# Start-up split work shared between engines, norm factors broadcast by matmul without a diagonal tile, and a new step order for the interleaved attention plan

A Trainium2 kernel in Tile, reviewed for correctness before it was run.

## The reference

~~~python
import math
import jax, jax.numpy as jnp
from jax import lax
import numpy as np
D_MODEL = 1024
BATCH = 1
SEQ = 256
DEPTH = 1
DEC_BATCH = 8
DEC_SEQ = 8
PAST_LEN = 1024
PAGE_SIZE = 128
HEAD_DIM = 64
N_HEADS_MOBA = 8
N_HEADS_SB = 8
W_MOBA = N_HEADS_MOBA * HEAD_DIM
W_SB = N_HEADS_SB * HEAD_DIM
MOBA_BLOCK = 256
MOBA_TOPK = 3
Q_BLOCK = 128
ROPE_THETA = 10000.0
D_FF = ((8 * D_MODEL // 3 + 255) // 256) * 256
RMS_EPS = 1e-6
D_IN = 3 * W_MOBA + 3 * W_SB + 2 * D_MODEL
kernel_name = 'hybrid_moba_stickbreaking_decode_step'
def rms_norm(x, g):
    xf = x.astype(jnp.float32)
    y = xf * lax.rsqrt(jnp.mean(xf * xf, axis=-1, keepdims=True) + RMS_EPS)
    return (y * g.astype(jnp.float32)).astype(x.dtype)
def rope(x, pos):
    half = HEAD_DIM // 2
    inv = ROPE_THETA ** (-jnp.arange(half, dtype=jnp.float32) / half)
    ang = pos.astype(jnp.float32)[:, None] * inv[None, :]
    cos = jnp.cos(ang)[None, :, None, :]
    sin = jnp.sin(ang)[None, :, None, :]
    xf = x.astype(jnp.float32)
    x1, x2 = xf[..., :half], xf[..., half:]
    out = jnp.concatenate([x1 * cos - x2 * sin, x2 * cos + x1 * sin], axis=-1)
    return out.astype(x.dtype)
def moba_block(q, k, v, q_pos):
    H, L, d = k.shape
    qc = q.shape[1]
    nb = L // MOBA_BLOCK
    kb = k.reshape(H, nb, MOBA_BLOCK, d)
    vb = v.reshape(H, nb, MOBA_BLOCK, d)
    k_mean = jnp.mean(kb.astype(jnp.float32), axis=2)
    cur = q_pos // MOBA_BLOCK
    gate = jnp.einsum('hqd,hnd->hqn', q.astype(jnp.float32), k_mean)
    full_past = jnp.arange(nb, dtype=jnp.int32)[None, :] < cur[:, None]
    gate = jnp.where(full_past[None], gate, -jnp.inf)
    n_sel = min(MOBA_TOPK, nb)
    _, top = lax.top_k(gate, n_sel)
    top_ok = top < cur[None, :, None]
    own = jnp.broadcast_to(cur[None, :, None], (H, qc, 1))
    sel = jnp.concatenate([top, own], axis=-1)
    sel_ok = jnp.concatenate([top_ok, jnp.ones((H, qc, 1), dtype=bool)], axis=-1)
    h_idx = jnp.arange(H)[:, None, None]
    k_sel = kb[h_idx, sel]
    v_sel = vb[h_idx, sel]
    s = jnp.einsum('hqd,hqnkd->hqnk', q, k_sel).astype(jnp.float32) / math.sqrt(d)
    k_pos = sel[..., None] * MOBA_BLOCK + jnp.arange(MOBA_BLOCK, dtype=jnp.int32)
    mask = sel_ok[..., None] & (k_pos <= q_pos[None, :, None, None])
    s = jnp.where(mask, s, -jnp.inf)
    p = jax.nn.softmax(s.reshape(H, qc, -1), axis=-1).reshape(s.shape)
    return jnp.einsum('hqnk,hqnkd->hqd', p.astype(v.dtype), v_sel)
def stick_breaking_block(q, k, v, q_pos):
    L = k.shape[1]
    z = jnp.einsum('hqd,hkd->hqk', q, k).astype(jnp.float32) / math.sqrt(HEAD_DIM)
    past = jnp.arange(L, dtype=jnp.int32)[None, :] < q_pos[:, None]
    log_keep = jnp.where(past[None], jax.nn.log_sigmoid(-z), 0.0)
    tail = lax.cumsum(log_keep, axis=2, reverse=True) - log_keep
    a = jnp.where(past[None], jnp.exp(jax.nn.log_sigmoid(z) + tail), 0.0)
    return jnp.einsum('hqk,hkd->hqd', a.astype(v.dtype), v)
def sweep_query_blocks(fn, q, k, v, q_start):
    B, H, T, d = q.shape
    qc = math.gcd(T, Q_BLOCK)
    nc = T // qc
    qb = q.reshape(B, H, nc, qc, d).transpose(0, 2, 1, 3, 4).reshape(B * nc, H, qc, d)
    idx = jnp.arange(B * nc, dtype=jnp.int32)
    def step(args):
        q_blk, i = args
        b, c = i // nc, i % nc
        q_pos = q_start + c * qc + jnp.arange(qc, dtype=jnp.int32)
        return fn(q_blk, k[b], v[b], q_pos)
    out = lax.map(step, (qb, idx))
    return out.reshape(B, nc, H, qc, d).transpose(0, 2, 1, 3, 4).reshape(B, H, T, d)
def gather_pages(cache, page_table):
    g = cache[page_table]
    nb, npg, ps, h, d = g.shape
    return g.reshape(nb, npg * ps, h, d)
def decoder_layer(x, pos_start, past, w):
    (g_mix, w_in, w_branch_moba, w_branch_sb, w_out,
     g_ffn, w_ffn_gate, w_ffn_up, w_ffn_down) = w
    B, T, _ = x.shape
    h = rms_norm(x, g_mix)
    proj = jnp.einsum('btd,de->bte', h, w_in)
    cuts = [W_MOBA, 2 * W_MOBA, 3 * W_MOBA, 3 * W_MOBA + W_SB,
            3 * W_MOBA + 2 * W_SB, 3 * W_MOBA + 3 * W_SB, 3 * W_MOBA + 3 * W_SB + D_MODEL]
    qa, ka, va, qs, ks, vs, ga, gs = jnp.split(proj, cuts, axis=-1)
    pos = pos_start + jnp.arange(T, dtype=jnp.int32)
    qa = rope(qa.reshape(B, T, N_HEADS_MOBA, HEAD_DIM), pos)
    ka = rope(ka.reshape(B, T, N_HEADS_MOBA, HEAD_DIM), pos)
    va = va.reshape(B, T, N_HEADS_MOBA, HEAD_DIM)
    qs = qs.reshape(B, T, N_HEADS_SB, HEAD_DIM)
    ks = ks.reshape(B, T, N_HEADS_SB, HEAD_DIM)
    vs = vs.reshape(B, T, N_HEADS_SB, HEAD_DIM)
    new_rows = (ka, va, ks, vs)
    if past is None:
        full = new_rows
    else:
        full = tuple(jnp.concatenate([p.astype(n.dtype), n], axis=1) for p, n in zip(past, new_rows))
    bhtd = lambda t: t.transpose(0, 2, 1, 3)
    ka_f, va_f, ks_f, vs_f = (bhtd(t) for t in full)
    L = ka_f.shape[2]
    pad = (-L) % MOBA_BLOCK
    ka_f = jnp.pad(ka_f, ((0, 0), (0, 0), (0, pad), (0, 0)))
    va_f = jnp.pad(va_f, ((0, 0), (0, 0), (0, pad), (0, 0)))
    o_a = sweep_query_blocks(moba_block, bhtd(qa), ka_f, va_f, pos_start)
    o_s = sweep_query_blocks(stick_breaking_block, bhtd(qs), ks_f, vs_f, pos_start)
    o_a = o_a.transpose(0, 2, 1, 3).reshape(B, T, W_MOBA)
    o_s = o_s.transpose(0, 2, 1, 3).reshape(B, T, W_SB)
    merged = (jax.nn.sigmoid(ga) * jnp.einsum('btw,wd->btd', o_a, w_branch_moba)
              + jax.nn.sigmoid(gs) * jnp.einsum('btw,wd->btd', o_s, w_branch_sb))
    x = x + jnp.einsum('btd,de->bte', merged, w_out)
    h2 = rms_norm(x, g_ffn)
    ff = jax.nn.silu(jnp.einsum('btd,df->btf', h2, w_ffn_gate)) * jnp.einsum('btd,df->btf', h2, w_ffn_up)
    x = x + jnp.einsum('btf,fd->btd', ff, w_ffn_down)
    return x, new_rows
def setup_inputs(seed: int = 0) -> dict:
    key = jax.random.key(seed)
    ks = jax.random.split(key, 20)
    n_pages = PAST_LEN // PAGE_SIZE
    n_used = DEC_BATCH * n_pages
    n_pool = n_used + n_used // 4
    f32 = jnp.float32
    def nrm(k, shape, scale):
        return jax.random.normal(k, shape, f32) * scale
    cshape_a = (DEPTH, n_pool, PAGE_SIZE, N_HEADS_MOBA, HEAD_DIM)
    cshape_s = (DEPTH, n_pool, PAGE_SIZE, N_HEADS_SB, HEAD_DIM)
    page_table = jax.random.permutation(ks[6], n_pool)[:n_used].reshape(DEC_BATCH, n_pages).astype(jnp.int32)
    return {
        'x_prompt': nrm(ks[0], (BATCH, SEQ, D_MODEL), 1.0),
        'x_sample': nrm(ks[1], (DEC_BATCH, DEC_SEQ, D_MODEL), 1.0),
        'cache_moba_k': nrm(ks[2], cshape_a, 1.0),
        'cache_moba_v': nrm(ks[3], cshape_a, 1.0),
        'cache_sb_k': nrm(ks[4], cshape_s, 1.0),
        'cache_sb_v': nrm(ks[5], cshape_s, 1.0),
        'page_table': page_table,
        'g_mix': 1.0 + nrm(ks[7], (DEPTH, D_MODEL), 0.02),
        'w_in': nrm(ks[8], (DEPTH, D_MODEL, D_IN), D_MODEL ** -0.5),
        'w_branch_moba': nrm(ks[9], (DEPTH, W_MOBA, D_MODEL), W_MOBA ** -0.5),
        'w_branch_sb': nrm(ks[10], (DEPTH, W_SB, D_MODEL), W_SB ** -0.5),
        'w_out': nrm(ks[11], (DEPTH, D_MODEL, D_MODEL), D_MODEL ** -0.5),
        'g_ffn': 1.0 + nrm(ks[12], (DEPTH, D_MODEL), 0.02),
        'w_ffn_gate': nrm(ks[13], (DEPTH, D_MODEL, D_FF), D_MODEL ** -0.5),
        'w_ffn_up': nrm(ks[14], (DEPTH, D_MODEL, D_FF), D_MODEL ** -0.5),
        'w_ffn_down': nrm(ks[15], (DEPTH, D_FF, D_MODEL), D_FF ** -0.5),
        'g_final': 1.0 + nrm(ks[16], (D_MODEL,), 0.02),
    }
def reference(x_prompt, x_sample, cache_moba_k, cache_moba_v, cache_sb_k, cache_sb_v,
              page_table, g_mix, w_in, w_branch_moba, w_branch_sb, w_out,
              g_ffn, w_ffn_gate, w_ffn_up, w_ffn_down, g_final):
    past_len = page_table.shape[1] * PAGE_SIZE
    xp, xs = x_prompt, x_sample
    rows_p = ([], [], [], [])
    rows_s = ([], [], [], [])
    for l in range(DEPTH):
        w = (g_mix[l], w_in[l], w_branch_moba[l], w_branch_sb[l], w_out[l],
             g_ffn[l], w_ffn_gate[l], w_ffn_up[l], w_ffn_down[l])
        xp, new_p = decoder_layer(xp, 0, None, w)
        past = (gather_pages(cache_moba_k[l], page_table), gather_pages(cache_moba_v[l], page_table),
                gather_pages(cache_sb_k[l], page_table), gather_pages(cache_sb_v[l], page_table))
        xs, new_s = decoder_layer(xs, past_len, past, w)
        for acc, r in zip(rows_p, new_p):
            acc.append(r)
        for acc, r in zip(rows_s, new_s):
            acc.append(r)
    y_prompt = rms_norm(xp, g_final)
    y_sample = rms_norm(xs, g_final)
    return (y_prompt, y_sample,
            jnp.stack(rows_p[0]), jnp.stack(rows_p[1]), jnp.stack(rows_p[2]), jnp.stack(rows_p[3]),
            jnp.stack(rows_s[0]), jnp.stack(rows_s[1]), jnp.stack(rows_s[2]), jnp.stack(rows_s[3]))
_drawn_inputs = setup_inputs
def setup_inputs(seed=0):
    import zlib
    import numpy as np
    out = dict(_drawn_inputs(seed))
    spreads = {}
    factors = {'g_mix': 2.86, 'g_ffn': 4.052, 'g_final': 2.861}
    for name, (base, spread) in spreads.items():
        noise = np.random.default_rng([zlib.crc32(name.encode()), seed]).standard_normal(out[name].shape)
        drawn = base * np.exp(spread * noise) if base else spread * noise
        out[name] = __import__('jax').numpy.asarray(drawn.astype(out[name].dtype))
    for name, factor in factors.items():
        out[name] = (out[name] * factor).astype(out[name].dtype)
    return out
~~~

## The kernel before

This version passed the check below.

Parts that the change does not touch are left out, as marked.

~~~python
import numpy as np
import concourse.bass as bass
import concourse.tile as tile
from concourse import mybir
F32 = mybir.dt.float32
F32R = mybir.dt.float32r
I32 = mybir.dt.int32
AF = mybir.ActivationFunctionType
ALU = mybir.AluOpType
AX = mybir.AxisListType
PSUM = bass.MemoryType.PSUM
P = 128
D = 1024
KD = 8
NP_ = 256
NS = 64
T = NP_ + NS
DEC_B, DEC_S = 8, 8
H, HD = 8, 64
HP = H // 2
FF = 2816
KF = FF // P
N_PAGES, PAGE = 8, 128
PAST = N_PAGES * PAGE
OWN = DEC_S
NCOL = OWN + PAST
EPS = 1e-6
NEG = -1e30
SCALE = 0.125
SB, TB, OB, DB = 2, 3, 1, 2
RB = 6
PACE = 2
FIRST = "wcwcwcc"
ORDERED = {mybir.EngineType.PE, mybir.EngineType.Pool, mybir.EngineType.SP}
STARTED = ORDERED | {mybir.EngineType.DVE, mybir.EngineType.Activation}
WR, WB = 3, 3
NORM = 3
GROUPS = (2, 2, 2, 2), (8,), (8,)
WARM, KEEP = 10, 6
NSMALL = 24 + 2 * OWN + 4 + 1
NINT = 2 + DEC_B * N_PAGES + 2 * DEC_B
FB = 7
ORDER = (
    "ddddddddsdsddsasdddpaaaddesdsdaapaegadddasdpsepggapaadpddsps"
    "pegddppdsaggagpsapeggapaagpesspgpsadggddsaaagedgaaged"
)
def r32(ap):
    return ap.bitcast(F32)
class Loads:
    def __init__(self, needs, parts, split):
        self.parts, self.split = parts, split
        self.todo = [load for need in needs for load in need]
        self.raw, self.got = [], {"w": [], "c": []}
        self.begun, self.used = {"w": 0, "c": 0}, {"w": 0, "c": 0}
        self.ready = 0
    def begin(self, kinds, tile=None):
        for c in kinds:
            i = [kind for kind, _ in self.todo].index(c)
            load = self.todo.pop(i)[1]
            (self.raw if c == "w" else self.got["c"]).append(tile or load())
            self.begun[c] += 1
    def split_one(self, cols=slice(None)):
        if not cols.start:
            self.got["w"].append(self.parts())
        self.split(*(t[:, cols] for t in (*self.got["w"][-1], self.raw[0])))
        if not cols.stop:
            self.raw.pop(0)
            self.ready += 1
    def feed(self):
        while self.raw and self.ready - self.used["w"] < WB:
            self.split_one()
        left, held, begun = [], set(), 0
        for kind, load in self.todo:
# ... lines 74 to 77 left out
            if free and kind not in held:
                tile = load()
                (self.raw if kind == "w" else self.got["c"]).append(tile)
                self.begun[kind] += 1
                begun += kind == "c"
# ... lines 83 to 86 left out
    def take(self, kind):
        self.used[kind] += 1
        return self.got[kind].pop(0)
class Plan:
    def __init__(self, loads, **streams):
        self.loads = loads
        self.steps = {name[0]: (gen, next(gen)) for name, gen in streams.items()}
        self.done = set()
    def run(self):
        for c in ORDER:
# ... lines 97 to 99 left out
            self.done.add(mark)
            self.loads.feed()
            if step:
                self.steps[c] = gen, step
        assert not self.steps
class Net:
    def __init__(self, nc, tc, I, O):
        self.nc, self.tc, self.I, self.O = nc, tc, I, O
        self.n = 0
    def uid(self, s):
        self.n += 1
        return f"{s}_{self.n}"
    def split(self, hi, lo, raw):
        self.nc.scalar.activation(hi, raw, AF.Copy)
        self.nc.vector.tensor_tensor(lo, raw, r32(hi), ALU.subtract)
    def load_weights(self, src, n):
        raw = self.wpool.tile([P, 1024], F32, name=self.uid("wr"), tag="wr", bufs=WR)
        self.nc.sync.dma_start(raw[:, :n], src)
        return raw
    def weight_parts(self):
        return [self.wpool.tile([P, 1024], F32R, name=self.uid(tag), tag=tag, bufs=WB) for tag in ("wh", "wl")]
    def weights(self, src, shape):
        n = int(np.prod(shape))
        if self.loads.got["w"]:
            hi, lo = self.loads.take("w")
        else:
            raw = self.load_weights(src, n)
            hi, lo = self.weight_parts()
            self.split(hi[:, :n], lo[:, :n], raw[:, :n])
        if len(shape) == 2:
            return [t[:, :n].rearrange("p (a b) -> p a b", a=shape[0]) for t in (hi, lo)]
        return [t[:, :n].rearrange("p (a b c) -> p a b c", a=shape[0], b=shape[1]) for t in (hi, lo)]
    def acc(self, ps, pairs, first=True, last=True, groups=None):
        nc = self.nc
        todo = []
        for n in groups or [1] * len(pairs):
            g, pairs = pairs[:n], pairs[n:]
            todo += [(wh, x) for (wh, _), xs in g for x in xs] + [(wl, xh) for (_, wl), (xh, _) in g]
        for i, (w, x) in enumerate(todo):
            nc.tensor.matmul(ps, w, x, start=first and i == 0, stop=last and i == len(todo) - 1)
    def dense_ps(self, cols=T):
        self.turn = not self.turn
        tag, bufs = ("t", TB) if self.wide and self.turn else ("d", DB)
        return self.pp.tile([P, cols], F32, name=self.uid("dps"), tag=tag, bufs=bufs)
    def page_rows(self):
        ints = self.small[:, NSMALL:].bitcast(I32)
        nk = DEC_B * N_PAGES
        self.pidx = ints[:, 0:2]
# ... lines 148 to 150 left out
        for h in range(2):
            nc.gpsimd.tensor_scalar(self.idx_v[:, h], self.idx_v[:, h], 32, h, op0=ALU.mult, op1=ALU.add)
            nc.gpsimd.tensor_tensor(self.idx_v[:, h], self.idx_v[:, h], pidx[:, 1:2].to_broadcast([P, DEC_B]), ALU.add)
    def constants2(self):
        nc, I, c = self.nc, self.I, self.cpool
        self.ident = c.tile([P, P], F32, name="ident")
        self.ones = c.tile([P, P], F32, name="ones")
        self.warm = c.tile([P, 1], F32, name="warm")
        turn = self.fpool.tile([P, HP, T], F32, name="turn", tag="F5", bufs=FB)
        self.cosr, self.sinr = turn[:, 0], turn[:, 1]
        self.rstd = c.tile([P, T], F32, name="rstd")
        self.rtok = c.tile([P, 3], F32, name="rtok")
        self.diag = c.tile([P, P], F32, name="diag")
        self.small = c.tile([P, NSMALL + NINT], F32, name="small")
        self.g_mix, self.g_ffn, self.g_fin = (self.small[:, 8 * i:8 * i + 8] for i in range(3))
        self.own_mask = [self.small[:, 24 + OWN * i:24 + OWN * (i + 1)] for i in range(2)]
        self.order = self.small[:, 24 + 2 * OWN:24 + 2 * OWN + 4]
        self.eps = self.small[:, 24 + 2 * OWN + 4:24 + 2 * OWN + 5]
        nc.vector.memset(self.ones, 1.0)
        self.keep_warm(WARM)
    def keep_warm(self, n):
        warm = self.pp.tile([P, P], F32, name=self.uid("warm"), tag="t", bufs=TB)
        for _ in range(n):
            self.nc.tensor.matmul(warm, self.ones, self.ones, start=True, stop=True)
    def keep_busy(self):
        mm = self.nc.tensor.matmul
        warm = self.pp.tile([P, 512], F32, name=self.uid("warm"), tag="t", bufs=TB)
        x = self.fh.rearrange("p f t -> p (f t)")
        one = self.ones.bitcast(mybir.dt.bfloat16)
        for w, v in ((x[:, :P], x[:, 0:1].to_broadcast([P, 512])), (x[:, :P], x[:, 0:1024:2]), (x[:64, :P], x[:64, :512]),
                     (one[:, :P], one[:, None, :].to_broadcast([P, 2, 256]).rearrange("p a b -> p a b"))):
            for _ in range(4):
                mm(warm, w, v, start=True, stop=True)
    def constants3(self):
        nc, I = self.nc, self.I
        nc.sync.dma_start(self.cosr, I["c_cos"])
        nc.sync.dma_start(self.sinr, I["c_sin"])
        nc.sync.dma_start(self.ident, I["c_ident"])
        nc.sync.dma_start(self.diag, I["c_diag"])
    def add_square(self, acc, x, e):
        nc = self.nc
        apart = acc.shape[1] == 2 and e == KD - 1
        sq = acc[:, int(apart)] if e == 0 or apart else self.stg.tile([P, T], F32, name=self.uid("sq"), tag="y", bufs=3)
        nc.scalar.activation(sq, x, AF.Square)
        if e and not apart:
            nc.vector.tensor_add(acc[:, 0], acc[:, 0], sq)
    def rsqrt(self, acc, r):
        nc = self.nc
        ps = self.pp.tile([P, T], F32, name=self.uid("cs"), tag="o", bufs=OB)
        tmp = self.stg.tile([P, 9], F32, name=self.uid("nw"), tag="nw", bufs=1)
        v, w, q = tmp[:, 0:3], tmp[:, 3:6], tmp[:, 6:9]
        for i, x in enumerate(acc):
            sums = ps[:, 3 * i:3 * i + 3]
            for t in range(3):
                c = min(P * t, T - P)
                nc.tensor.matmul(sums[:, t:t + 1], x[:, c:c + P], self.ones[:, 0:1], start=True, stop=True)
            if i:
                nc.vector.tensor_add(q, q, sums)
            else:
                nc.vector.tensor_copy(q, sums)
        nc.scalar.activation(r, q, AF.Sqrt, bias=self.eps, scale=1.0 / D)
        nc.vector.tensor_scalar(v, q, 1.0 / D, EPS, op0=ALU.mult, op1=ALU.add)
        nc.vector.reciprocal(r, r)
        nc.vector.tensor_mul(w, r, r)
        nc.vector.scalar_tensor_tensor(w, w, -0.5, v, op0=ALU.mult, op1=ALU.mult)
        nc.vector.scalar_tensor_tensor(r, w, 1.5, r, op0=ALU.add, op1=ALU.mult)
        dg = self.stg.tile([P, T], F32, name=self.uid("dg"), tag="y", bufs=3)
        nc.vector.tensor_tensor(dg[:, :NP_].rearrange("p (t c) -> p t c", t=2), self.ident[:, None, :].to_broadcast([P, 2, P]),
                                r[:, 0:2, None].to_broadcast([P, 2, P]), ALU.mult)
        nc.vector.tensor_scalar(dg[NS:, NP_:], self.ident[NS:, NS:], r[NS:, 2:3], None, op0=ALU.mult)
        return dg
    def along(self, dg):
        nc = self.nc
        out = self.pp.tile([P, T], F32, name=self.uid("rb"), tag="o", bufs=OB)
        nc.tensor.matmul(out[:, :NP_], self.ones, dg[:, :NP_], start=True, stop=True)
        nc.tensor.matmul(out[:, NP_:], self.ones[NS:], dg[NS:, NP_:], start=True, stop=True)
        return out
    def load_x(self):
        nc = self.nc
        xp = self.xpool
        xs = xp.tile([P, KD, T + NS], F32R, name="xs")
        self.xh, self.xs = xs[:, :, :T], xs[:, :, NP_:]
        self.xl = xp.tile([P, KD, T], F32R, name="xl")
        x = self.tmp0.tile([P, KD, T], F32, name="x0")
        sq = self.tmp0.tile([P, KD, T], F32, name="sq0")
        w0 = self.wpool.tile([P, 1024], F32, name=self.uid("wr"), tag="wr", bufs=WR)
        cols = slice(0, 512), slice(512, None)
        for k, c in enumerate(cols):
            nc.scalar.dma_start(w0[:, c], self.I["w_in"][0][:, 4 * k:4 * k + 4])
        self.loads.begin("w", tile=w0)
        for g in range(4):
            s = slice(2 * g, 2 * g + 2)
            nc.sync.dma_start(x[:, s], self.I["x"][:, s])
            if g == 0:
                nc.sync.dma_start(self.small, self.I["c_small"])
        self.loads.begin("ww")
        nc.scalar.activation(self.warm, self.ones[:, 0:1], AF.Sqrt)
        for k in range(0, KD, 2):
            nc.gpsimd.tensor_tensor(sq[:, k:k + 2], x[:, k:k + 2], x[:, k:k + 2], ALU.mult)
        for k in range(KD):
            g = self.g_mix[:, k:k + 1]
            nc.scalar.activation(self.xh[:, k], x[:, k], AF.Copy, scale=g)
            nc.vector.scalar_tensor_tensor(self.xl[:, k], x[:, k], g, r32(self.xh[:, k]), op0=ALU.mult, op1=ALU.subtract)
            if k in (1, 3):
                self.loads.split_one(cols[k // 2])
            if k == 7:
                self.loads.split_one()
        nc.scalar.activation(self.xs[:, :, NS:], r32(self.xl[:, :, NP_:]), AF.Copy)
        for n in (4, 2):
            nc.vector.tensor_add(sq[:, :n], sq[:, :n], sq[:, n:2 * n])
        self.sq = self.stg.tile([P, T], F32, name="sq", tag="y", bufs=3)
        nc.vector.tensor_add(self.sq, sq[:, 0], sq[:, 1])
    def first_norm(self):
        nc = self.nc
        nc.scalar.activation(self.rstd, self.along(self.dg), AF.Copy)
        nc.vector.tensor_mul(self.cosr, self.cosr, self.rstd)
        nc.vector.tensor_mul(self.sinr, self.sinr, self.rstd)
    def project(self, f, groups=None):
        w = self.weights(self.I["w_in"][f], (KD, P))
        ps = self.dense_ps()
        self.acc(ps, [((w[0][:, k], w[1][:, k]), (self.xh[:, k], self.xl[:, k])) for k in range(KD)], groups=groups)
        return ps
    def branch_tiles(self, br):
        t = {n: self.fpool.tile([P, HP, T], F32, name=f"{n}T{br}", tag="F5", bufs=FB) for n in ("q", "k")}
        t["v"] = self.vpool.tile([P, 2, H * HD], F32, name=f"v{br}")
        t["vs"] = self.vpool.tile([P, H * HD], F32, name=f"vs{br}")
        t["o"] = self.opool.tile([P, HP, T], F32, name=f"oT{br}")
        self.nc.vector.memset(t["vs"][NS:], 0.0)
        return t
    def qk_tile(self, br, which, hp, ps):
        nc = self.nc
        y = self.B[br]["qk"[which]][:, hp]
        if br == 0:
            rot = self.stg.tile([P, T], F32, name=self.uid("rot"), tag="rot", bufs=2)
            for q in range(4):
                s = q ^ 1
                nc.scalar.activation(rot[32 * q:32 * q + 32], ps[32 * s:32 * s + 32], AF.Copy)
            nc.vector.tensor_mul(y, ps, self.cosr)
            nc.vector.tensor_mul(rot, rot, self.sinr)
            nc.vector.tensor_add(y, y, rot)
        else:
            nc.vector.tensor_mul(y, ps, self.rstd)
    def gen_v_half(self, br, c):
        nc, st = self.nc, self.stg
        cs = slice(256 * c, 256 * c + 256)
        for i in range(2):
            yield (), None
# ... lines 298 to 301 left out
            ps = self.dense_ps(256)
            a = slice(i * P, i * P + P)
            self.acc(ps, [((self.xh[:, k, a], self.xl[:, k, a]), w[k]) for k in range(KD)])
            nc.scalar.activation(t["v"][:, i, cs], ps, AF.Copy, scale=self.rtok[:, i:i + 1])
        yield (), f"v{br}{c}"
        ps = self.dense_ps(256)
        for k in range(KD):
            for j in range(2):
                nc.tensor.matmul(ps, self.xs[:, k], w[k][j], start=k + j == 0, stop=k + j == KD)
        tmp = st.tile([P, T], F32, name=self.uid("vt"), tag="rot", bufs=2)[:NS, :256]
        nc.scalar.activation(tmp, ps[NS:P], AF.Copy, scale=self.rtok[NS:P, 2:3])
        nc.vector.scalar_tensor_tensor(t["vs"][:NS, cs], ps[:NS], self.rtok[:NS, 2:3], tmp, op0=ALU.mult, op1=ALU.add)
    def store(self):
        for br, t in self.B.items():
            for hp in range(HP):
                self.nc.sync.dma_start(self.O[f"k{br}"][hp], t["k"][:, hp])
            for i in range(2):
                self.nc.sync.dma_start(self.O[f"v{br}"][i * P:(i + 1) * P], t["v"][:, i])
            self.nc.sync.dma_start(self.O[f"v{br}"][NP_:], t["vs"][:NS])
    def gen_qk(self, br):
        for which, hp in [(w, h) for w in range(2) for h in range(HP)]:
            yield (), f"qk{br}{which}{hp}"
            if which + hp == 0:
                self.B[br] = self.branch_tiles(br)
                todo = []
            f = 8 * br + 4 * which + hp
            todo.append((which, hp, self.project(f, GROUPS[min(f, len(GROUPS) - 1)])))
            if f < NORM:
                if f == NORM - 1:
                    self.dg = self.rsqrt([self.sq], self.rtok)
                    self.nc.scalar.activation(self.rtok[:NS, 2:3], self.rtok[NS:, 2:3], AF.Copy)
                continue
            if f == NORM:
                self.first_norm()
            while todo:
                self.qk_tile(br, *todo.pop(0))
# ... lines 338 to 340 left out
    def gen_gate(self, br):
        for e in range(KD):
            yield ("v01",) if br == 0 else ("o03",), None
            n = 8 * br + e
            if n % HP == 0:
                self.gates.append(self.fpool.tile([P, HP, T], F32, name=f"gate{n // HP}", tag="F5", bufs=FB))
            ps = self.project(16 + n)
            y = self.stg.tile([P, T], F32, name=self.uid("y"), tag="y", bufs=3)
            self.nc.vector.tensor_mul(y, ps, self.rstd)
            self.nc.scalar.activation(self.gates[n // HP][:, n % HP], y, AF.Sigmoid)
    def gen_prompt(self, br):
        nc, w = self.nc, self.work
        for u in range(2):
            if br == 1 and u == 0:
                nc.vector.scalar_tensor_tensor(self.diag, self.ident, NEG, self.diag, op0=ALU.mult, op1=ALU.add)
            a = []
            for half in range(2):
                n = NP_ - half * P
                z = w.tile([P, 2, 2, n], F32, name=self.uid("z"), tag=f"pz{half}", bufs=1)
                yield (f"qk{br}13",), None
                t = self.B[br]
                q, k = t["q"], t["k"]
                S = [bank.rearrange("p (i k) -> p i k", i=2)
                     for bank in (self.dense_ps(2 * n), self.pp.tile([P, 2 * n], F32, name=self.uid("S2"), tag="t", bufs=TB))]
                for i in range(2):
                    for e in range(2):
                        r = slice(HD * e, HD * e + HD)
                        nc.tensor.matmul(S[e][:, i], q[r, 2 * u + i, half * P:half * P + P],
                                         k[r, 2 * u + i, half * P:NP_], start=True, stop=True)
                for e in range(2):
                    nc.vector.tensor_tensor(z[:, e, :, 0:P], S[e][:, :, 0:P], self.diag[:, None, :].to_broadcast([P, 2, P]), ALU.add)
                    if half == 0:
                        nc.scalar.activation(z[:, e, :, P:], S[e][:, :, P:], AF.Copy)
                zh = z.rearrange("p e i k -> p (e i) k")
                zf = z.rearrange("p e i k -> p (e i k)")
                if br == 0:
                    sm = w.tile([P, 16], F32, name=self.uid("sm"), tag="sm", bufs=2)
                    mx, sums, rs = sm[:, 0:4], sm[:, 4:8], sm[:, 8:12]
                    nc.vector.tensor_reduce(mx, zh, AX.X, ALU.max)
                    nc.vector.tensor_scalar(mx, mx, -SCALE, None, op0=ALU.mult)
                    for h in range(4):
                        nc.scalar.activation(zh[:, h], zh[:, h], AF.Exp, bias=mx[:, h:h + 1], scale=SCALE,
                                             accum_out=sums[:, h:h + 1])
                    nc.vector.reciprocal(rs, sums)
                    for h in range(4):
                        nc.vector.tensor_scalar(zh[:, h], zh[:, h], rs[:, h:h + 1], None, op0=ALU.mult)
                else:
                    s = w.tile([P, 4, n], F32, name=self.uid("s"), tag="s0", bufs=1)
                    kp = w.tile([P, 4, n], F32, name=self.uid("kp"), tag="s2", bufs=1)
                    nc.scalar.activation(kp.rearrange("p h k -> p (h k)"), zf, AF.Sigmoid, scale=-SCALE)
                    nc.scalar.activation(s.rearrange("p h k -> p (h k)"), zf, AF.Sigmoid, scale=SCALE)
                    nc.vector.memset(zh[:, :, 0:1], 1.0)
                    for h in range(4):
                        nc.vector.tensor_tensor_scan(zh[:, h, 1:], kp[:, h, :n - 1], self.zeros.to_broadcast([P, n - 1]),
                                                     initial=1.0, op0=ALU.mult, op1=ALU.add)
                    nc.vector.tensor_mul(zh, s, zh)
                a.append(zh)
            yield (), None
            pt0 = w.tile([P, 4, P], F32, name=self.uid("pt"), tag="pta", bufs=1)
            pt1 = w.tile([P, 4, 2, P], F32, name=self.uid("pt"), tag="ptb", bufs=1)
            for g in range(3):
                tp = self.pp.tile([P, 512], F32, name=self.uid("tp"), tag="t", bufs=TB)
                for i in range(4):
                    if g == 2:
                        src = a[0][:, i, 0:P]
                    else:
                        h, half = 2 * g + i // 2, i % 2
                        src = a[half][:, h, (1 - half) * P:(2 - half) * P]
                    nc.tensor.transpose(tp[:, i * P:(i + 1) * P], src, self.ident)
                if g == 2:
                    nc.vector.tensor_copy(pt0.rearrange("p h k -> p (h k)"), tp)
                else:
                    nc.scalar.activation(pt1[:, 2 * g:2 * g + 2].rearrange("p h a k -> p (h a k)"), tp, AF.Copy)
            yield (f"v{br}1",), f"prompt{br}{u}"
            po = self.dense_ps(2 * NP_).rearrange("p (i q) -> p i q", i=2)
            for i in range(2):
                for kt in (1, 0):
                    for e in range(2):
                        h = 2 * e + i
                        r = slice(HD * e, HD * e + HD)
                        c0 = (2 * (2 * u + i) + e) * HD
                        mv = pt1[:, h].rearrange("p a k -> p (a k)") if kt else pt0[:, h]
# ... lines 423 to 425 left out
    def load_k(self, br, b, half):
        raw = self.craw.tile([P, 4, 512], F32, name=self.uid("kr"), tag="cr", bufs=RB)
# ... lines 428 to 437 left out
    def load_v(self, br, b, half):
        raw = self.craw.tile([P, 4, 512], F32, name=self.uid("vr"), tag="cr", bufs=RB)
# ... lines 440 to 443 left out
    def gen_scores(self, br, u, box):
        nc, w = self.nc, self.work
        for half in range(2):
            yield (f"qk{br}{int(br or half)}3",), f"s{br}{u}" if half else None
            raw = [self.loads.take("c") for x in range(2)]
            if half == 0:
                QS = self.queries(br, u)
                box["S"] = []
                p = box["p"] = w.tile([P, 8, N_PAGES, 16], F32, name=self.uid("p"), tag="p", bufs=1)
                if br == 0:
                    st = box["st"] = w.tile([P, 32], F32, name=self.uid("st"), tag="st", bufs=2)
                else:
                    s = box["s"] = w.tile([P, NCOL], F32, name=self.uid("s"), tag="s0", bufs=1)
                    kp = box["kp"] = w.tile([P, NCOL + 1], F32, name=self.uid("kp"), tag="s2", bufs=1)
# ... lines 458 to 461 left out
            S = self.pp.tile([P, 512], F32, name=self.uid("S"), tag="s", bufs=SB)
# ... lines 463 to 496 left out
    def own_scores(self, br, u, QS):
        nc = self.nc
        own = self.pp.tile([P, 512], F32, name=self.uid("own"), tag="t", bufs=TB)
# ... lines 500 to 504 left out
        zo = self.work.tile([P, OWN], F32, name=self.uid("zo"), tag="zo", bufs=2)
        nc.vector.tensor_tensor(zo, own[:, :OWN], self.own_mask[br], ALU.add)
        return zo
    def softmax(self, br, u, box):
        nc, w = self.nc, self.work
        p = box["p"]
        pown = w.tile([P, P], F32, name=self.uid("pown"), tag="pown", bufs=2)
# ... lines 512 to 540 left out
    def gen_keys(self, br, u, box):
        yield (f"s{br}{u}",), None
        nc, w, p, pown = self.nc, self.work, box["p"], box["pown"]
        tp = self.pp.tile([P, 512], F32, name=self.uid("tp"), tag="t", bufs=TB)
        nc.tensor.transpose(tp[:, :P], pown, self.ident)
        pto = w.tile([P, P], F32, name=self.uid("pto"), tag="pto", bufs=1)
        nc.vector.tensor_copy(pto, tp[:, :P])
        PT = []
        pf = p.rearrange("p j g q -> p j (g q)")
        for g in range(2):
            tp = self.pp.tile([P, 512], F32, name=self.uid("tp"), tag="t", bufs=TB)
            for i in range(4):
                nc.tensor.transpose(tp[:, i * P:(i + 1) * P], pf[:, 4 * g + i], self.ident)
            pt = w.tile([P, 4, P], F32, name=self.uid("pt"), tag=f"pt{g}", bufs=1)
# ... lines 555 to 560 left out
    def gen_values(self, br, u, box, last):
        nc, t, w = self.nc, self.B[br], self.work
        for half in range(2):
            if half:
                yield (f"v{br}1",), f"pv{br}{u}"
            else:
                yield (f"o{last}",) if last else (), None
                PT = box["PT"]
                po = self.pp.tile([P, 256], F32, name=self.uid("po"), tag="o", bufs=OB)
# ... lines 570 to 576 left out
        o = box["o"] = w.tile([P, 256], F32, name=self.uid("o"), tag="o", bufs=1)
# ... lines 578 to 581 left out
    def gen_end(self, br, u, box):
        yield (f"pv{br}{u}",), f"o{br}{u}"
        nc, t, o = self.nc, self.B[br], box["o"]
        tp = self.pp.tile([P, 512], F32, name=self.uid("tp"), tag="t", bufs=TB)
        for i in range(2):
            nc.tensor.transpose(tp[:, i * P:(i + 1) * P], o[:, i * P:(i + 1) * P], self.ident)
        for i in range(2):
            for e in range(2):
                r = slice(HD * e, HD * e + HD)
                src = tp[r, i * P:(i + 1) * P].rearrange("p (x g h q) -> p g x h q", x=2, g=2, h=4)[:, :, :, 2 * i + e]
                dst = t["o"][r, i::2, NP_ + 16 * u:NP_ + 16 * u + 16].rearrange("p g (x q) -> p g x q", x=2)
                if e:
                    nc.scalar.activation(dst, src, AF.Copy)
                else:
                    nc.vector.tensor_copy(dst, src)
    def branch(self, b, e2, o):
        w = self.weights(self.I[f"w_b{b}"][e2], (2, HP, P))
        for e in range(2):
            n = 8 * b + 2 * e2 + e
            gate = self.gates[n // HP][:, n % HP]
            ps = self.dense_ps()
            self.acc(ps, [((w[0][:, e, k], w[1][:, e, k]), o[k]) for k in range(HP)])
            self.nc.vector.tensor_mul(gate, ps, gate)
    def gen_branch(self):
        yield ("o03", "prompt11"), None
        w = self.work
        hold = [w.tile([P, n, T], F32R, name=f"o_{tag}", tag=tag, bufs=1)
# ... lines 609 to 611 left out
        for hp in range(HP):
            self.split(*o[hp], self.B[0]["o"][:, hp])
        for e2 in range(KD // 2):
            yield (), None
            self.branch(0, e2, o)
    def merge_branches(self):
        nc, m = self.nc, self.mpool
        oh = m.tile([P, HP, T], F32R, name="oh")
        ol = m.tile([P, HP, T], F32R, name="ol")
        for hp in range(HP):
            self.split(oh[:, hp], ol[:, hp], self.B[1]["o"][:, hp])
        mh = m.tile([P, KD, T], F32R, name="mh")
        ml = m.tile([P, KD, T], F32R, name="ml")
        for e2 in range(KD // 2):
            self.branch(1, e2, [(oh[:, k], ol[:, k]) for k in range(HP)])
            for n in range(2 * e2, 2 * e2 + 2):
                a, c = (self.gates[i // HP][:, i % HP] for i in (n, n + KD))
                nc.vector.tensor_add(a, a, c)
                self.split(mh[:, n], ml[:, n], a)
        return mh, ml
    def out_proj(self, mh, ml):
        nc, I = self.nc, self.I
        q, y = self.qpool, self.stg
        self.x1 = x1 = q.tile([P, KD, T], F32, name="x1")
        self.x1h = xh = q.tile([P, KD, T], F32R, name="x1h")
        self.x1l = xl = q.tile([P, KD, T], F32R, name="x1l")
        self.rstd2 = rstd = q.tile([P, T], F32, name="rstd2")
        nc.sync.dma_start(x1, I["x"])
        acc = self.acc1 = q.tile([P, 1, T], F32, name="acc1")
        def part(e, k0, k1):
            w, ps = made[e]
            self.acc(ps, [((w[0][:, k], w[1][:, k]), (mh[:, k], ml[:, k])) for k in range(k0, k1)], first=k0 == 0, last=k1 == KD)
        made = {}
        for e in range(KD):
# ... lines 646 to 652 left out
            ps = made.pop(e)[1]
            nc.vector.tensor_add(x1[:, e], ps, x1[:, e])
            g = self.g_ffn[:, e:e + 1]
            nc.scalar.activation(xh[:, e], x1[:, e], AF.Copy, scale=g)
            nc.vector.scalar_tensor_tensor(xl[:, e], x1[:, e], g, r32(xh[:, e]), op0=ALU.mult, op1=ALU.subtract)
            self.add_square(acc, x1[:, e], e)
            if e == 2:
                self.store()
    def gated(self, f, gate, up):
        nc, y, rstd = self.nc, self.stg, self.rstd2
        a = y.tile([P, T], F32, name=self.uid("a"), tag="y", bufs=3)
        nc.vector.tensor_mul(a, gate, rstd)
        s = y.tile([P, T], F32, name=self.uid("s"), tag="rot", bufs=2)
        nc.scalar.activation(s, a, AF.Silu)
        nc.vector.tensor_mul(s, s, rstd)
        v = y.tile([P, T], F32, name=self.uid("v"), tag="y", bufs=3)
        nc.vector.tensor_mul(v, up, s)
        self.split(self.fh[:, f], self.fl[:, f], v)
    def feed_forward(self):
        nc, I, y = self.nc, self.I, self.stg
        x1, xh, xl, rstd = self.x1, self.x1h, self.x1l, self.rstd2
        self.fh = self.ffpool.tile([P, KF, T], F32R, name="fh")
        self.fl = self.ffpool.tile([P, KF, T], F32R, name="fl")
        pss = []
        for f in range(KF):
            for i in range(2):
                w = self.weights(I["w_ff"][f, i], (KD, P))
                pss.append(self.dense_ps())
                self.acc(pss[-1], [((w[0][:, k], w[1][:, k]), (xh[:, k], xl[:, k])) for k in range(KD)])
                if (f, i) == (1, 0):
                    nc.scalar.activation(rstd, self.along(dg), AF.Copy)
                    self.gated(0, pss.pop(0), pss.pop(0))
            if f == 0:
                dg = self.rsqrt([self.acc1[:, 0]], self.rtok)
            else:
                self.gated(f, pss.pop(0), pss.pop(0))
        acc = self.qpool.tile([P, 2, T], F32, name="acc2")
        xg = self.ffpool.tile([P, KD, T], F32, name="xg")
        for e in range(KD):
            ps = self.dense_ps()
            k0 = 0
            for kn in (8, 7, 7):
                w = self.weights(I["w_down"][e][:, k0:k0 + kn], (kn, P))
                self.acc(ps, [((w[0][:, k], w[1][:, k]), (self.fh[:, k0 + k], self.fl[:, k0 + k])) for k in range(kn)],
                         first=k0 == 0, last=k0 + kn == KF)
                k0 += kn
            nc.vector.tensor_add(x1[:, e], ps, x1[:, e])
            self.add_square(acc, x1[:, e], e)
            nc.scalar.activation(xg[:, e], x1[:, e], AF.Copy, scale=self.g_fin[:, e:e + 1])
            if e == 1:
                nc.scalar.activation(self.warm, acc[:, 0, 0:1], AF.Sqrt)
        dg = self.rsqrt([acc[:, i] for i in range(2)], self.rtok)
        self.keep_warm(KEEP)
        rstd = self.along(dg)
        side = self.stg.tile([P, T], F32, name="side", tag="rot", bufs=2)
        nc.scalar.activation(side, rstd, AF.Copy)
        self.keep_busy()
        e = 0
        for i, n in enumerate((1, 1, 2, 2, 2)):
            s = slice(e, e + n)
            engine, r = (nc.vector, rstd) if e + n < KD else (nc.gpsimd, side)
            engine.tensor_tensor(x1[:, s], xg[:, s], r[:, None, :].to_broadcast([P, n, T]), ALU.mult)
            (nc.scalar if i % 2 else nc.sync).dma_start(self.O["y"][:, s], x1[:, s])
            e += n
    def needs(self):
        I = self.I
        w = lambda src, shape=None: ("w", lambda: self.load_weights(src, KD * P))
        dense = []
        for br in range(2):
            dense += [[w(I["w_in"][8 * br + f])] for f in range(8)]
# ... lines 723 to 726 left out
        def cache(load, br, u, half):
            return [("c", lambda x=x: load(br, 2 * u + x, half)) for x in range(2)]
        scores, rest = [], []
        for br in range(2):
# ... lines 731 to 733 left out
        streams = {"d": iter(dense), "g": iter(gates), "s": iter(scores), "a": iter(rest)}
        return [next(streams[c], None) if c in streams else [] for c in ORDER]
    def build(self):
        from contextlib import ExitStack
# ... lines 738 to 753 left out
        def dense():
            self.wide = True
            yield from self.gen_qk(0)
            self.wide = False
# ... lines 758 to 767 left out
        with ExitStack() as top:
            pool = lambda n, **k: tc.tile_pool(name=n, bufs=1, **k)
            self.pp = top.enter_context(pool("pp", space=PSUM))
            self.cpool = top.enter_context(pool("cpool"))
            self.wpool = top.enter_context(pool("wpool"))
            self.stg = top.enter_context(pool("stg"))
            self.fpool = top.enter_context(pool("fpool"))
            self.opool = top.enter_context(pool("opool"))
            self.vpool = top.enter_context(pool("vpool"))
            with ExitStack() as mid:
                self.xpool = mid.enter_context(pool("xpool"))
                self.craw = mid.enter_context(pool("craw"))
                self.constants2()
                self.loads = Loads(self.needs(), self.weight_parts, self.split)
                with pool("tmp0") as self.tmp0, tc.manual_schedule(engines=STARTED):
                    self.load_x()
                self.page_rows()
                self.constants3()
                self.loads.begin(FIRST)
                self.work = mid.enter_context(pool("work"))
                self.QS = [self.work.tile([P, HP, P], F32, name=f"QS{i}") for i in range(2)]
                self.zeros = self.work.tile([P, 1], F32, name="zeros")
                for t in (*self.QS, self.zeros):
                    nc.vector.memset(t, 0.0)
                Plan(self.loads, scores=scores(), attention=attention(), ends=ends(), dense=dense(), prompts=prompts(), gates=gates()).run()
            self.wide = True
            with pool("qpool") as self.qpool:
                with pool("mpool") as self.mpool:
# ... lines 796 to 798 left out
def layouts(i):
    a = {}
    f = lambda x: np.ascontiguousarray(x)
    xp, xs = np.asarray(i["x_prompt"]), np.asarray(i["x_sample"])
    x = np.concatenate([xp[0, ::-1], xs[:, ::-1].reshape(NS, D)])
    a["x"] = f(x.T.reshape(KD, P, T).transpose(1, 0, 2))
    def tiles(w, k, n):
        return f(np.asarray(w).reshape(k, P, n, P).transpose(2, 1, 0, 3))
    w = np.asarray(i["w_in"])[0]
    cols = lambda lo, hi: tiles(w[:, lo:hi], KD, (hi - lo) // P)
# ... lines 809 to 839 left out
    pos = np.concatenate([np.arange(NP_ - 1, -1, -1), np.tile(PAST + np.arange(DEC_S - 1, -1, -1), DEC_B)]).astype(np.float32)
# ... lines 841 to 848 left out
OUTS = {
# ... lines 850 to 852 left out
def program(arrays):
    import concourse.bacc as bacc
    nc = bacc.Bacc("TRN2", target_bir_lowering=False, num_devices=1)
    I = {n: nc.dram_tensor(f"in_{n}", v.shape, mybir.dt.from_np(v.dtype), kind="ExternalInput").ap() for n, v in arrays.items()}
    O = {n: nc.dram_tensor(f"out_{n}", s, F32, kind="ExternalOutput").ap() for n, s in OUTS.items()}
# ... lines 858 to 878 left out
~~~

## The change

The change shortens the start and the tail of the kernel. Part of the hi/lo splitting in `load_x` moves to GpSimd and DVE, the small constants are loaded first, and a third weight tile is split before the plan begins. `along` now broadcasts the per-token norm factor by using `rtok` columns as a zero-step stationary operand against the identity, so the diagonal tile and the filler matmuls of the tail are gone. The `ORDER` string is rearranged for better overlap, and the final scaling and its stores are divided more finely.

~~~diff
--- before.py
+++ after.py
@@ -28,22 +28,23 @@
 NEG = -1e30
 SCALE = 0.125
 SB, TB, OB, DB = 2, 3, 1, 2
 RB = 6
+HI_DVE = (1,)
 PACE = 2
 FIRST = "wcwcwcc"
 ORDERED = {mybir.EngineType.PE, mybir.EngineType.Pool, mybir.EngineType.SP}
 STARTED = ORDERED | {mybir.EngineType.DVE, mybir.EngineType.Activation}
 WR, WB = 3, 3
 NORM = 3
 GROUPS = (2, 2, 2, 2), (8,), (8,)
-WARM, KEEP = 10, 6
+WARM = 10
 NSMALL = 24 + 2 * OWN + 4 + 1
 NINT = 2 + DEC_B * N_PAGES + 2 * DEC_B
 FB = 7
 ORDER = (
-    "ddddddddsdsddsasdddpaaaddesdsdaapaegadddasdpsepggapaadpddsps"
-    "pegddppdsaggagpsapeggapaagpesspgpsadggddsaaagedgaaged"
+    "dddddddsddsddsasddpdaaddesdasddaaaegapdddaspseggappaadpddsps"
+    "pegpdddpsaggapsapegggapaagpegsspgspdadagsdaagedgaaged"
 )
 def r32(ap):
     return ap.bitcast(F32)
 class Loads:
@@ -58,12 +59,12 @@
             i = [kind for kind, _ in self.todo].index(c)
             load = self.todo.pop(i)[1]
             (self.raw if c == "w" else self.got["c"]).append(tile or load())
             self.begun[c] += 1
-    def split_one(self, cols=slice(None)):
+    def split_one(self, cols=slice(None), **engine):
         if not cols.start:
             self.got["w"].append(self.parts())
-        self.split(*(t[:, cols] for t in (*self.got["w"][-1], self.raw[0])))
+        self.split(*(t[:, cols] for t in (*self.got["w"][-1], self.raw[0])), **engine)
         if not cols.stop:
             self.raw.pop(0)
             self.ready += 1
     def feed(self):
@@ -108,11 +109,11 @@
         self.n = 0
     def uid(self, s):
         self.n += 1
         return f"{s}_{self.n}"
-    def split(self, hi, lo, raw):
+    def split(self, hi, lo, raw, engine=None):
         self.nc.scalar.activation(hi, raw, AF.Copy)
-        self.nc.vector.tensor_tensor(lo, raw, r32(hi), ALU.subtract)
+        (engine or self.nc.vector).tensor_tensor(lo, raw, r32(hi), ALU.subtract)
     def load_weights(self, src, n):
         raw = self.wpool.tile([P, 1024], F32, name=self.uid("wr"), tag="wr", bufs=WR)
         self.nc.sync.dma_start(raw[:, :n], src)
         return raw
@@ -171,17 +172,8 @@
     def keep_warm(self, n):
         warm = self.pp.tile([P, P], F32, name=self.uid("warm"), tag="t", bufs=TB)
         for _ in range(n):
             self.nc.tensor.matmul(warm, self.ones, self.ones, start=True, stop=True)
-    def keep_busy(self):
-        mm = self.nc.tensor.matmul
-        warm = self.pp.tile([P, 512], F32, name=self.uid("warm"), tag="t", bufs=TB)
-        x = self.fh.rearrange("p f t -> p (f t)")
-        one = self.ones.bitcast(mybir.dt.bfloat16)
-        for w, v in ((x[:, :P], x[:, 0:1].to_broadcast([P, 512])), (x[:, :P], x[:, 0:1024:2]), (x[:64, :P], x[:64, :512]),
-                     (one[:, :P], one[:, None, :].to_broadcast([P, 2, 256]).rearrange("p a b -> p a b"))):
-            for _ in range(4):
-                mm(warm, w, v, start=True, stop=True)
     def constants3(self):
         nc, I = self.nc, self.I
         nc.sync.dma_start(self.cosr, I["c_cos"])
         nc.sync.dma_start(self.sinr, I["c_sin"])
@@ -213,18 +205,14 @@
         nc.vector.reciprocal(r, r)
         nc.vector.tensor_mul(w, r, r)
         nc.vector.scalar_tensor_tensor(w, w, -0.5, v, op0=ALU.mult, op1=ALU.mult)
         nc.vector.scalar_tensor_tensor(r, w, 1.5, r, op0=ALU.add, op1=ALU.mult)
-        dg = self.stg.tile([P, T], F32, name=self.uid("dg"), tag="y", bufs=3)
-        nc.vector.tensor_tensor(dg[:, :NP_].rearrange("p (t c) -> p t c", t=2), self.ident[:, None, :].to_broadcast([P, 2, P]),
-                                r[:, 0:2, None].to_broadcast([P, 2, P]), ALU.mult)
-        nc.vector.tensor_scalar(dg[NS:, NP_:], self.ident[NS:, NS:], r[NS:, 2:3], None, op0=ALU.mult)
-        return dg
-    def along(self, dg):
-        nc = self.nc
-        out = self.pp.tile([P, T], F32, name=self.uid("rb"), tag="o", bufs=OB)
-        nc.tensor.matmul(out[:, :NP_], self.ones, dg[:, :NP_], start=True, stop=True)
-        nc.tensor.matmul(out[:, NP_:], self.ones[NS:], dg[NS:, NP_:], start=True, stop=True)
+    def along(self, r, tag="o", bufs=OB):
+        out = self.pp.tile([P, T], F32, name=self.uid("rb"), tag=tag, bufs=bufs)
+        for t, k in enumerate((slice(None), slice(None), slice(NS, P))):
+            n = k.indices(P)
+            n = n[1] - n[0]
+            self.nc.tensor.matmul(out[:, P * t:P * t + n], r[k, t:t + 1].to_broadcast([n, P]), self.ident[k, k], start=True, stop=True)
         return out
     def load_x(self):
         nc = self.nc
         xp = self.xpool
@@ -234,36 +222,39 @@
         x = self.tmp0.tile([P, KD, T], F32, name="x0")
         sq = self.tmp0.tile([P, KD, T], F32, name="sq0")
         w0 = self.wpool.tile([P, 1024], F32, name=self.uid("wr"), tag="wr", bufs=WR)
         cols = slice(0, 512), slice(512, None)
+        nc.scalar.dma_start(self.small, self.I["c_small"])
         for k, c in enumerate(cols):
             nc.scalar.dma_start(w0[:, c], self.I["w_in"][0][:, 4 * k:4 * k + 4])
         self.loads.begin("w", tile=w0)
         for g in range(4):
             s = slice(2 * g, 2 * g + 2)
             nc.sync.dma_start(x[:, s], self.I["x"][:, s])
-            if g == 0:
-                nc.sync.dma_start(self.small, self.I["c_small"])
         self.loads.begin("ww")
         nc.scalar.activation(self.warm, self.ones[:, 0:1], AF.Sqrt)
+        for k in range(KD):
+            g = self.g_mix[:, k:k + 1]
+            if k in HI_DVE:
+                nc.vector.tensor_scalar(self.xh[:, k], x[:, k], g, None, op0=ALU.mult)
+            else:
+                nc.scalar.activation(self.xh[:, k], x[:, k], AF.Copy, scale=g)
+            nc.vector.scalar_tensor_tensor(self.xl[:, k], x[:, k], g, r32(self.xh[:, k]), op0=ALU.mult, op1=ALU.subtract)
+            if k in (1, 3):
+                self.loads.split_one(cols[k // 2], engine=nc.gpsimd)
+            if k == 7:
+                self.loads.split_one()
         for k in range(0, KD, 2):
             nc.gpsimd.tensor_tensor(sq[:, k:k + 2], x[:, k:k + 2], x[:, k:k + 2], ALU.mult)
-        for k in range(KD):
-            g = self.g_mix[:, k:k + 1]
-            nc.scalar.activation(self.xh[:, k], x[:, k], AF.Copy, scale=g)
-            nc.vector.scalar_tensor_tensor(self.xl[:, k], x[:, k], g, r32(self.xh[:, k]), op0=ALU.mult, op1=ALU.subtract)
-            if k in (1, 3):
-                self.loads.split_one(cols[k // 2])
-            if k == 7:
-                self.loads.split_one()
         nc.scalar.activation(self.xs[:, :, NS:], r32(self.xl[:, :, NP_:]), AF.Copy)
+        self.loads.split_one()
         for n in (4, 2):
             nc.vector.tensor_add(sq[:, :n], sq[:, :n], sq[:, n:2 * n])
         self.sq = self.stg.tile([P, T], F32, name="sq", tag="y", bufs=3)
         nc.vector.tensor_add(self.sq, sq[:, 0], sq[:, 1])
     def first_norm(self):
         nc = self.nc
-        nc.scalar.activation(self.rstd, self.along(self.dg), AF.Copy)
+        nc.scalar.activation(self.rstd, self.along(self.rtok), AF.Copy)
         nc.vector.tensor_mul(self.cosr, self.cosr, self.rstd)
         nc.vector.tensor_mul(self.sinr, self.sinr, self.rstd)
     def project(self, f, groups=None):
         w = self.weights(self.I["w_in"][f], (KD, P))
@@ -327,9 +318,9 @@
             f = 8 * br + 4 * which + hp
             todo.append((which, hp, self.project(f, GROUPS[min(f, len(GROUPS) - 1)])))
             if f < NORM:
                 if f == NORM - 1:
-                    self.dg = self.rsqrt([self.sq], self.rtok)
+                    self.rsqrt([self.sq], self.rtok)
                     self.nc.scalar.activation(self.rtok[:NS, 2:3], self.rtok[NS:, 2:3], AF.Copy)
                 continue
             if f == NORM:
                 self.first_norm()
@@ -679,12 +670,12 @@
                 w = self.weights(I["w_ff"][f, i], (KD, P))
                 pss.append(self.dense_ps())
                 self.acc(pss[-1], [((w[0][:, k], w[1][:, k]), (xh[:, k], xl[:, k])) for k in range(KD)])
                 if (f, i) == (1, 0):
-                    nc.scalar.activation(rstd, self.along(dg), AF.Copy)
+                    nc.scalar.activation(rstd, self.along(self.rtok), AF.Copy)
                     self.gated(0, pss.pop(0), pss.pop(0))
             if f == 0:
-                dg = self.rsqrt([self.acc1[:, 0]], self.rtok)
+                self.rsqrt([self.acc1[:, 0]], self.rtok)
             else:
                 self.gated(f, pss.pop(0), pss.pop(0))
         acc = self.qpool.tile([P, 2, T], F32, name="acc2")
         xg = self.ffpool.tile([P, KD, T], F32, name="xg")
@@ -700,21 +691,17 @@
             self.add_square(acc, x1[:, e], e)
             nc.scalar.activation(xg[:, e], x1[:, e], AF.Copy, scale=self.g_fin[:, e:e + 1])
             if e == 1:
                 nc.scalar.activation(self.warm, acc[:, 0, 0:1], AF.Sqrt)
-        dg = self.rsqrt([acc[:, i] for i in range(2)], self.rtok)
-        self.keep_warm(KEEP)
-        rstd = self.along(dg)
+        self.rsqrt([acc[:, i] for i in range(2)], self.rtok)
+        rstd = self.along(self.rtok)
         side = self.stg.tile([P, T], F32, name="side", tag="rot", bufs=2)
-        nc.scalar.activation(side, rstd, AF.Copy)
-        self.keep_busy()
-        e = 0
-        for i, n in enumerate((1, 1, 2, 2, 2)):
-            s = slice(e, e + n)
-            engine, r = (nc.vector, rstd) if e + n < KD else (nc.gpsimd, side)
-            engine.tensor_tensor(x1[:, s], xg[:, s], r[:, None, :].to_broadcast([P, n, T]), ALU.mult)
+        nc.scalar.activation(side, self.along(self.rtok, "t", TB), AF.Copy)
+        for e in range(KD):
+            engine, r = (nc.vector, rstd) if e < 6 else (nc.gpsimd, side)
+            engine.tensor_tensor(x1[:, e], xg[:, e], r, ALU.mult)
+        for i, s in enumerate((slice(0, 1), slice(1, 2), slice(2, 4), slice(6, 7), slice(4, 6), slice(7, 8))):
             (nc.scalar if i % 2 else nc.sync).dma_start(self.O["y"][:, s], x1[:, s])
-            e += n
     def needs(self):
         I = self.I
         w = lambda src, shape=None: ("w", lambda: self.load_weights(src, KD * P))
         dense = []
~~~

## The check

The check is the build for the chip, then a run in the instruction-level simulator with its race detector on. The run must end, and the outputs must be finite and agree with the reference within bounds. The ways it can end:

A. it passes
B. a data race: two accesses to the same memory (SBUF, PSUM or DRAM) that nothing orders, a PSUM bank conflict among them
C. a semaphore race: a wait that different increments can meet, or an increment or clear that is not ordered with a wait and can change what the wait sees
D. deadlock or hang: instructions wait on each other for ever, whether the build finds the cycle, the simulator stops, or the run times out
E. NaN or inf turns up in an output or on the way
F. wrong values: finite, but they differ from the reference by more than the check allows
G. a read of memory that was never written or still holds another tile's data, or an access out of bounds
H. the build refuses the kernel: no space, an operand or instruction that the hardware rules do not allow, or a check of the builder such as low-precision accumulation
I. the chip stops the program with an error

## The review, before the run

**Step order (highest risk).** Both `ORDER` strings hold 33 d, 16 s, 24 a, 16 p, 8 e and 16 g. That fits 8+6+8+6+5 dense yields, 24 attention yields and 16 prompt yields, so no stream yields `None` in `needs` and `assert not self.steps` holds.

Walking the new string by position:
- The first `s` is at 8, after seven `d`. It needs `qk003`, which was done at position 4.
- The second `s` (11) needs `qk013`, done at 9.
- The values half that needs `v01` is at 22; `v01` is done at 20.
- Branch 1 scores start at 58; `qk113` is done at 41.
- Ends land at 25, 35, 46, 62, 78, 88, 106 and 112. Each follows its `pv` mark and precedes the next values step that asks for `o{last}`.
- `gen_gate(1)` starts at 81; `o03` is done at 62.
- `gen_branch` starts at 96; `prompt11` is done at 95.

**Slots across the new order.**
- Tag "p" (one buffer): the fifth `s` (26) now precedes the keys step of u=1 (28). The third `s`, first `a`, fourth `s` already had this shape. The PE work of that `s` does not wait on the keys step.
- Tags "s0" and "s2": no branch 1 prompt half lies between the two halves of a score (58/60, 69/75, 90/91, 94/101, against prompt halves at 64, 68, 83, 87).
- Tag "o" in PSUM is held between the two halves of a values step, and nothing else takes it there.
- Tag "F5": nine tiles share seven slots. `turn` and q of branch 0 are free before gates 2 and 3. k stays until `store`, as before.

**Load queues.** `load_x` now splits three weights, so `ready` is 3 with `WB = 3`, and `FIRST` refills `raw` to 3. Six weights are begun, as before. Each `feed` restores three ready parts, so `weights` should not fall into its direct-load branch and shift the order. The 64 cache loads follow the same `ORDER` as the takes, six deep, two per step.

**`split_one`.** `slice(0, 512)` appends parts and does not pop. `slice(512, None)` pops and does not append. The two whole splits follow. `raw` holds exactly three entries, so no pop hits an empty list.

**`along`.** The matmul gives the sum over p of r[p,t]·ident[p,c], which is r[c,t]. For t=2 both operands start at partition 64 with K=64 and fill columns 256 to 319. All 320 columns are written, 1280 bytes in one bank. Each matmul has `start=True` and nothing accumulates, so the bit clearing that the Trainium skill's PSUM page describes does no harm. The ACT copy rewrites only `rtok[:NS, 2:3]`; the t=2 column reads rows 64 to 127. Apart from that copy, `rtok` is not rewritten between each `rsqrt` and its `along`.

**Start-up engines.** Inside `manual_schedule` each engine keeps code order. Every new edge points backwards in the code: `small` to `g_mix`, ACT hi to Pool lo, DVE xh to DVE xl. GpSimd touches only SBUF here. The Pool `sq` products now come after the splits and before the adds that read them.

**Tail.** The slices 0, 1, 2–3, 6, 4–5 and 7 cover all eight. DVE reads `rstd` from the "o" bank and ACT reads the second copy from a "t" bank. GpSimd reads `side` in SBUF. Each DVE product has one PSUM input. No use of `KEEP`, `keep_busy` or `self.dg` remains in the code shown.

**Numerics.** xh of k=1 is rounded to F32R by DVE instead of ACT, and xl subtracts the stored value, so hi+lo still restores x·g. The broadcast adds only zeros to one product.

**Least trust.** The first `s` before the eighth `d` comes first. If the half 0 code of branch 0 in the omitted lines touched k, it would read an unwritten slice. The yield `int(br or half)` states that it does not. Next come the zero-step stationary operand and the F32R output on GpSimd, which the builder could refuse.

Chances: A 88%, B 1%, C 1%, D 3%, E 1%, F 2%, G 1%, H 3%, I 0%.

Forecast: A.

## The result

The version passed the check. It also gave the right result on a Trainium2 chip.

## Which parts matter

Each of these was run through the same check:

- the change without its part at lines 217 to 238 (from `dg = self.stg.tile([P, T], F32, name=self.uid("dg"), tag="y", bufs=3)`) of the kernel before: was refused by the build ("IndexError: slice (None, Some(256), None) for dimension 1 is out of range [0, 3] for [128, 3] /   line 746, in dense: yield from self.gen_qk(0) /   line 329, in gen_qk: self.first_norm()")

## Why

**The broadcast.** `rsqrt` fills column t of `rtok` from tokens starting at `c = min(P * t, T - P)`, which gives 0, 128 and 192. So row 64 + c of column 2 belongs to token 256 + c. `along` takes `slice(NS, P)` for that column, on `r` and on `self.ident[k, k]`, and writes columns 256 to 319.

Each output is one stored factor times 1.0 plus products with zero. All three matmuls use `start=True` on separate columns, so none depends on old PSUM contents.

Rows 0 to 63 of column 2 would have been a quiet slip. After the first norm they would still be right, because `self.nc.scalar.activation(self.rtok[:NS, 2:3], self.rtok[NS:, 2:3], AF.Copy)` copies the upper rows there. After the second and third norms they hold tokens 192 to 255, and the sample tokens would be scaled by prompt factors (not run).

**Caller and helper together.** The run that kept the old `rsqrt` and `along` (its part reaches to line 238 in `load_x`, where the added load of `small` goes in) was refused with "IndexError: slice (None, Some(256), None) for dimension 1 is out of range [0, 3] for [128, 3]". The new `first_norm` hands over `self.rtok`, while the old body slices `dg[:, :NP_]`. This decides only that the call and the helper had to change together. It does not test the arithmetic of the new broadcast separately.

**Start-up.** All five engines are in `STARTED`, and every dependency of `load_x` runs from earlier code to later code. ACT writes the high weight part before Pool subtracts. DVE writes `xh` for k=1 before it forms `xl`. Pool forms `sq` before the DVE adds read it. The graph has no cycle.

`raw` holds three weights: the `w0` halves pop one, the split at `k == 7` pops one, and the added `self.loads.split_one()` pops the last. A fourth whole split would index an empty list (not run). The splits fill `WB = 3` part slots exactly.

DVE computes `xl` from the stored `r32(self.xh[:, k])`, so high plus low restores the product, to within the rounding of the low part, whichever engine rounded the high part.

**Step order.** The new string has 113 steps, with 33 d, 16 s, 24 a, 16 p, 8 e and 16 g. Among others, these marks hold:
- `qk003` is done at step 4 and wanted at 8.
- `qk013` is done at 9 and wanted at 11.
- `v01` is done at 20 and wanted at 22.
- `prompt11` is done at 95 and wanted at 96.
- `o12` is done at 106 and wanted at 109.

Moving the second `s` before the eighth `d` would ask for the last key tile before its projection (not run).

The seven F5 slots suffice. `turn` and the q tile of branch 0 have had their last use by step 61, while the third and fourth gate tiles come at steps 81 and 100.

**Tail.** The output slices are 0, 1, 2–3, 6, 4–5 and 7, which cover all eight values of `e`. A missing slice would leave part of `y` unwritten. ACT copies from its own "t" bank while DVE reads the "o" bank, so the two readers need not be kept apart. GpSimd reads `xg` and `side`, both in SBUF. With one "o" buffer, a second broadcast under that tag would have had to wait for the six DVE products; nothing run shows that variant.

**Not settled.** The evidence is one pass of the whole change and one refused partial version. The reorder, the GpSimd split and `HI_DVE` were not run separately, and some score, keys and plan lines are left out. The removed filler matmuls fed no output; their effect on speed is not shown.

## On a chip

This version also gave the right result on a Trainium2 chip, so correctness is not left open for the run that was made. Timing is: the Trainium skill's "TensorE: Matmul & The Clock Gate" says an idle window of about 3.4 µs drops the array to half clock, and no timing without the filler matmuls is shown. How often the chip run was repeated is not shown either.

## The review in hindsight

The forecast was right. The deciding steps were the count of all six streams against `ORDER`, the walk of each mark to its waiter, and the reduction of `along` to r[c,t] with its row offset for t=2.

Two closures were thinner than they read. "The PE work of that `s` does not wait on the keys step" rests partly on score lines that are left out; the stronger support, also given there, is that the third and fourth `s` already straddled the first `a` in the version that passed.

The broadcast check did not tie rows 64 to 127 back to `c = min(P * t, T - P)`, which is what makes those rows the sample tokens. The conclusion was right, but that line is where an offset slip would show.

The place named as least trusted, the first `s` before the eighth `d`, was sensibly chosen: it is a new order, and its safety rests on `int(br or half)` plus omitted code. The doubts about the zero-step stationary operand and the GpSimd output in F32R were answered by the build, which accepted both.

## What to carry to other kernels

When a helper's argument changes meaning, check every call site and the body together; here the new calls with the old body stopped at an index error on a [128, 3] tile. When a schedule string is permuted, recount each stream against its yields, then list for every mark the step that sets it and the step that needs it, and the one-buffer tags held between them. When a broadcast goes through a matmul with an identity, trace which token each row of the source column holds, above all where the last column overlaps the one before.
